# A change to a kernel

A Trainium2 kernel in Tile. Each change is traced through the code before it is run; then its result is given, and at the end why.

## The inputs

From the reference program:

~~~python
D_MODEL = 1024
BATCH = 1
SEQ = 1024
DEPTH = 1
N_MIXERS = 2
EPS = 1e-6
ATT_Q_HEADS = 16
ATT_KV_HEADS = 4
ATT_GROUP = ATT_Q_HEADS // ATT_KV_HEADS
ATT_HEAD_DIM = 64
WINDOW = 128
ATT_BLOCK = 128
REL_BUCKETS = 32
REL_MAX_DIST = 128
RET_HEADS = 4
RET_QK_DIM = D_MODEL // RET_HEADS
RET_V_DIM = 2 * RET_QK_DIM
RET_CHUNK = 128
ROPE_BASE = 10000.0
FFN_HIDDEN = -(-8 * D_MODEL // (3 * 256)) * 256
CHUNK = 64
N_MOD = 6
M_HEADS = 4
M_QK_DIM = 128
M_V_DIM = 256
M_QK_WIDTH = M_HEADS * M_QK_DIM
M_V_WIDTH = M_HEADS * M_V_DIM
CONV_WIDTH = 4
A_HEADS = 8
Q_LORA = 384
KV_LORA = 256
QK_NOPE = 128
QK_ROPE = 64
V_HEAD = 128
A_V_WIDTH = A_HEADS * V_HEAD
ROPE_THETA = 10000.0
Q_BLOCK = 128
N_BRANCHES = 2
IN_SIZES = (M_QK_WIDTH, M_QK_WIDTH, M_V_WIDTH, M_V_WIDTH, M_HEADS, M_HEADS,
            Q_LORA, KV_LORA, QK_ROPE, N_BRANCHES * D_MODEL)
D_IN = sum(IN_SIZES)
IN_SPLIT_POINTS = tuple(sum(IN_SIZES[:i + 1]) for i in range(len(IN_SIZES) - 1))
N_GROUPS = 4
def setup_inputs(seed=0):
    out = dict(first_inputs(seed))
    for name, value in second_inputs(seed + 1).items():
        if name != "x":
            out[name + "_2"] = value
    return out
def setup_inputs(seed=0):
    import zlib
    import numpy as np
    out = dict(_drawn_inputs(seed))
    spreads = {}
    factors = {'att_sink': 64.0,
     'mix_norm_pre': 3.931,
     'mix_norm_post': 2.864,
     'ffn_norm_pre': 2.675,
     'ffn_norm_post': 3.423,
     'mod_b_2': 3.458,
     'norm1_g_2': 8.0,
     'conv_b_2': 8.0,
     'igate_b_2': 64.0,
     'fgate_b_2': 7.545,
     'q_norm_g_2': 8.0,
     'kv_norm_g_2': 8.0,
     'w_uq_2': 3.751,
     'norm2_g_2': 5.39,
     'b_group_2': 7.762,
     'b_router_2': 8.0,
     'final_norm_g_2': 7.517}
    for name, (base, spread) in spreads.items():
        noise = np.random.default_rng([zlib.crc32(name.encode()), seed]).standard_normal(out[name].shape)
        drawn = base * np.exp(spread * noise) if base else spread * noise
        out[name] = __import__('jax').numpy.asarray(drawn.astype(out[name].dtype))
    for name, factor in factors.items():
        out[name] = (out[name] * factor).astype(out[name].dtype)
    return out
~~~

## The kernel

This version passes the check below. Parts that the changes do not touch are left out, as marked.

~~~python
import math
from contextlib import ExitStack
import numpy as np
import concourse.bass as bass
import concourse.tile as tile
from concourse import mybir
from concourse._compat import with_exitstack
F32 = mybir.dt.float32
F32R = mybir.dt.float32r
I32 = mybir.dt.int32
AF = mybir.ActivationFunctionType
OP = mybir.AluOpType
# ... lines 13 to 15 left out
D = 1024
# ... lines 17 to 22 left out
def row_bcast(src, n, parts=128, offset=0):
    return bass.AP(tensor=src.tensor, offset=src.offset + offset, ap=[[0, parts], [1, n]])
class Kernel:
    def __init__(self, ctx, tc, a):
        self.ctx, self.tc, self.nc, self.a = ctx, tc, tc.nc, a
    def consts(self):
        nc, a = self.nc, self.a
        self.const = self.ctx.enter_context(self.tc.tile_pool(name="const", bufs=1))
# ... lines 31 to 35 left out
        self.dram = self.ctx.enter_context(self.tc.tile_pool(name="dram", bufs=1, space=DRAM))
    def pools(self):
        tc, ctx = self.tc, self.ctx
        self.big = ctx.enter_context(tc.tile_pool(name="big", bufs=1))
        self.TL = self.region(3, "TL", F32R)
        self.Y = self.region(1, "Y")
        self.small = ctx.enter_context(tc.tile_pool(name="small", bufs=3))
        self.wp = ctx.enter_context(tc.tile_pool(name="wp", bufs=1))
        self.raw_bufs, self.hl_bufs = 3, 3
        self.k2p = ctx.enter_context(tc.tile_pool(name="k2p", bufs=1))
        self.ps = ctx.enter_context(tc.tile_pool(name="ps", bufs=1, space=PSUM))
    def k4(self, shape, name, dt=F32):
        return self.arena.tile(shape, dt, name=name, tag="k4", bufs=self.k4_bufs)
    def junk(self):
        return self.k2p.tile([128, D], mybir.dt.bfloat16, name="junk", tag="k2", bufs=4)
    def k3(self, shape, name, dt=F32):
        return self.arena.tile(shape, dt, name=name, tag="k3", bufs=8)
    def k2(self, shape, name, dt=F32):
        return self.k2p.tile(shape, dt, name=name, tag="k2", bufs=4)
    def h2(self, shape, name, dt=F32):
        return self.arena.tile(shape, dt, name=name, tag="h2", bufs=8)
    def vx(self, shape, name, dt=F32):
        return self.arena.tile(shape, dt, name=name, tag="vx", bufs=4)
    def region(self, r, name, dt=F32):
        return self.big.tile([128, 8, S], dt, name=name, tag=f"R{r}")
    def pmm(self, shape=(128, 512)):
        return self.ps.tile(list(shape), F32, name="mm", tag="mm", bufs=3)
    def ptp(self, shape=(128, 512)):
        return self.ps.tile(list(shape), F32, name="pt", tag="tp", bufs=2)
    def pss(self, shape=(128, 512)):
        return self.ps.tile(list(shape), F32, name="pss", tag="s", bufs=3)
    def pany(self, shape=(128, 512)):
        self.flip = not getattr(self, "flip", False)
        return self.pmm(shape) if self.flip else self.pss(shape)
# ... lines 70 to 93 left out
    def silu_col(self, cvec, name):
        nc = self.nc
        r = self.k2([8, 128], "crow")
        nc.sync.dma_start(r, cvec.rearrange("o (k p) -> (o k) p", p=128))
        ps = self.ptp()
        nc.tensor.transpose(ps[:, 0:8], r, self.ident[0:8, 0:8])
        out = self.const.tile([128, 8], F32, name=name)
        nc.scalar.activation(out, ps[:, 0:8], AF.Silu)
        return out
    def mod_rows(self, w, j, ccol, out, offset):
        nc = self.nc
        ps = self.pss()
        for k in range(8):
            raw = self.k4([128, D], "mraw")
            nc.sync.dma_start(raw, w[0, k * 128:k * 128 + 128, j * D:j * D + D])
# ... lines 109 to 118 left out
    def sumsq(self, src, junk):
        nc = self.nc
        ss = self.sm("ss", 1)
        nc.scalar.activation(junk, src, AF.Square, accum_out=ss)
        return ss
    def split(self, h, l, src, engine=None):
        self.nc.scalar.activation(h, src, AF.Copy)
        (engine or self.nc.vector).tensor_tensor(l, src, f32(h), op=OP.subtract)
# ... lines 127 to 137 left out
    def raw_unit(self, src, shape=(2, 512)):
        nc = self.nc
        raw = self.wp.tile([128, 1024], F32, name="raw", bufs=self.raw_bufs)
        if not isinstance(src, list):
            src = [src]
        n0 = 0
        raw_v = raw if shape is None else raw[:, :shape[0] * shape[1]].rearrange("p (a b) -> p a b", a=shape[0])
        for s in src:
            if len(src) == 1:
                nc.sync.dma_start(raw_v, s)
            else:
                w = s.shape[-1]
                nc.sync.dma_start(raw_v[:, :, n0:n0 + w], s)
                n0 += w
        return raw
    def wunit(self, src, shape=None, k4=False, dst=None, raw=None):
        n = 1024 if shape is None else shape[0] * shape[1]
        raw = (self.raw_unit(src, shape) if raw is None else raw)[:, :n]
        if dst is not None:
# ... lines 157 to 159 left out
        else:
            h = self.wp.tile([128, 1024], F32R, name="wh", bufs=self.hl_bufs)
            l = self.wp.tile([128, 1024], F32R, name="wl", bufs=self.hl_bufs)
        h, l = h[:, :n], l[:, :n]
        self.split(h, l, raw)
        if shape is not None:
# ... lines 166 to 168 left out
    def mm3(self, ps, triples):
        nc = self.nc
        n = len(triples)
        for i, (ah, al, bh, bl) in enumerate(triples):
            nc.tensor.matmul(ps, ah, bh, start=i == 0, stop=False)
            nc.tensor.matmul(ps, ah, bl, start=False, stop=False)
            nc.tensor.matmul(ps, al, bh, start=False, stop=i == n - 1)
    def mm3_steps(self, ps, triples, per):
        nc = self.nc
        n = len(triples)
        for i, (ah, al, bh, bl) in enumerate(triples):
            nc.tensor.matmul(ps, ah, bh, start=i == 0, stop=False)
            nc.tensor.matmul(ps, ah, bl, start=False, stop=False)
            nc.tensor.matmul(ps, al, bh, start=False, stop=i == n - 1)
            if i % per == per - 1 and i < n - 1:
                yield
# ... lines 185 to 195 stand in the diff
                if k == 0:
# ... lines 197 to 202 stand in the diff
                nc.tensor.matmul(ps[32 * q:32 * q + 32, 0:256], self.one[:, 0:32], acc[:, q * 256:(q + 1) * 256],
                                 start=True, stop=True, tile_position=(0, 32 * q))
            def quad(v):
                t = self.k2([128, 256], "quad")
                nc.sync.dma_start(t, bass.AP(tensor=v.tensor, offset=v.offset, ap=[[256, 4], [0, 32], [1, 256]]))
                return t
            t = self.k2([128, 256], "quad")
            nc.vector.tensor_tensor(t, ps[:, 0:256], quad(b[0, j * D:(j + 1) * D]), op=OP.add)
            if g is not None:
                nc.vector.scalar_tensor_tensor(t, t, g[0], quad(a[g[1]]), op0=OP.add, op1=OP.mult)
            d = self.r[name] = self.dram.tile([1, D], F32, name="r" + name)
            nc.sync.dma_start(d.rearrange("o (q n) -> (o q) n", q=4), t[0:128:32, :])
    def load_cols(self, pool, row, name, n=8):
# ... lines 216 to 218 left out
        ps = self.ptp()
# ... lines 220 to 223 left out
    def block1_attention(self):
# ... lines 225 to 228 left out
        with ExitStack() as ctx:
# ... lines 230 to 235 left out
            self.cc = self.silu_col(a["c"], "cc")
# ... lines 237 to 257 left out
            def x_to_T(half):
# ... lines 259 to 261 left out
                r = self.rstd(ss, 4, 1.0 / D)
# ... lines 263 to 265 left out
                for k in range(8):
                    ps = self.pany()
# ... lines 268 to 271 left out
                    if k % 2 == 0:
                        nc.scalar.activation(t, ps, AF.Copy)
# ... lines 274 to 300 left out
            self.mod_rows(ada_w, 1, self.cc, A1, ab[:, 8:16])
# ... lines 302 to 307 left out
            self.mod_rows(ada_w, 0, self.cc, B1, ab[:, 0:8])
# ... lines 309 to 311 left out
            def project(g, kvu, order, QW=None):
                KH, KL = self.k4([128, S], "KH", F32R), self.k4([128, S], "KL", F32R)
                V = self.arena.tile([128, NT, 64], F32, name="V", tag="v", bufs=2)
                Q = [[None] * 4 for _ in range(2)]
                G[g] = (KH, KL, V, Q)
                for u, half in order:
                    s = slice(half * 512, half * 512 + 512)
                    ps = self.pmm()
                    wh, wl = kvu if u is None else QW[u]
                    yield from self.mm3_steps(ps, [(wh[:, k], wl[:, k], TH[:, k, s], TL[:, k, s])
                                                   for k in range(8)], 3)
                    if u is None:
                        nc.scalar.activation(KH[0:64, s], ps[0:64], AF.Copy)
                        nc.scalar.activation(KH[64:128, s], ps[0:64], AF.Copy)
                        VT = self.k2([64, 512], "VT")
                        nc.scalar.activation(VT, ps[64:128], AF.Copy)
                        for p0 in (0, 64):
                            nc.vector.tensor_tensor(KL[p0:p0 + 64, s], ps[0:64], f32(KH[0:64, s]), op=OP.subtract)
                        if QW is None:
                            QW = q_units(g)
# ... lines 332 to 335 left out
                        nc.scalar.activation(V[:, 4 * half:4 * half + 4], pv, AF.Copy)
# ... lines 337 to 339 left out
                    nc.scalar.activation(qa[0:64], ps[0:64], AF.Copy, scale=0.125)
                    nc.scalar.activation(qb[64:128], ps[64:128], AF.Copy, scale=0.125)
# ... lines 342 to 347 left out
            def scores(g, n, bias):
# ... lines 349 to 376 left out
                for h in range(4):
                    if h == 3:
                        nc.scalar.activation(P[h][:, :w], P[h][:, :w], AF.Copy, scale=den[:, h:h + 1])
# ... lines 380 to 382 left out
            def values(g, n, P):
# ... lines 384 to 386 left out
                for kt in range(k0, k1):
# ... lines 388 to 392 left out
                    nc.scalar.activation(PT, ps, AF.Copy)
# ... lines 394 to 396 left out
                nc.scalar.activation(Y[:, n, 256 * g:256 * g + 256].rearrange("p (a b) -> p a b", a=2),
                                     po, AF.Copy)
            G = {}
            self.r, self.suffix = {}, {"ada": "", "mod": "_2"}
            mods = self.mod_steps("ada", self.cc, (("G1", 2, (0.0, "mix_norm_post")), ("A2", 4, (1.0, "ffn_norm_pre")),
# ... lines 402 to 408 left out
            for n in range(12):
                next(proj)
# ... lines 411 to 414 left out
            for n in range(32):
# ... lines 416 to 424 left out
                for _ in range(STEPS[g][n]):
                    next(proj, None)
                next(mods, None)
                values(g, n, P)
                if g == 3:
                    next(first)
                P = Pn
            for _ in mods:
                pass
            self.wo_raw = [self.raw_unit(self.wo_src(1, k)) for k in range(0, 6, 2)]
            for _ in first:
                pass
# ... lines 437 to 440 left out
    def out_proj(self, i, nh, units):
        TH, TL = self.TH, self.TL
        s = slice(i * 128, i * 128 + 128)
        ps = self.pmm()
        self.mm3(ps, [(TH[:, k, s], TL[:, k, s], units[k // 2][0][:, k % 2], units[k // 2][1][:, k % 2])
                      for k in range(8)])
        self.nc.scalar.activation(self.Y[:, i, nh * 512:nh * 512 + 512], ps, AF.Copy)
    def out_proj_first(self):
        units = [self.wo_unit(0, k) for k in range(0, 6, 2)]
        units.append(self.wo_unit(0, 6, [self.k4([128, D], n, F32R) for n in ("uh", "ul")]))
        for i in range(NT):
            s = slice(i * 128, i * 128 + 128)
            self.split(self.TH[:, :, s], self.TL[:, :, s], self.Y[:, i, :].rearrange("p (k q) -> p k q", k=8))
# ... lines 454 to 457 left out
    def residual_norm(self, i, G, A, xin, xout, xt):
# ... lines 459 to 461 left out
        G, A = view(G), view(A)
# ... lines 463 to 466 left out
        r = self.rstd(ss, 1, 1.0 / D)
# ... lines 468 to 471 left out
        r = self.rstd(ss, 1, 1.0 / D)
        nc.vector.scalar_tensor_tensor(Yi, xt, r, A, op0=OP.mult, op1=OP.mult)
        yield
    def xt_slot(self, i, last=False):
# ... lines 476 to 479 left out
        t = self.wp.tile([128, D], F32, name="xt", tag="raw", bufs=self.raw_bufs) if raw else t4([128, D], "xt")
        return t.rearrange("p (a b) -> p a b", a=2)
    def norms(self, make):
        live = []
        for i in range(NT):
            live.append(make(i))
            for t in live[:-4:-1]:
                next(t, None)
            yield
        for t in live[:-3:-1]:
            next(t)
        yield
        next(live[-1])
        yield
    def bcast(self, row, name):
        t = self.vx([128, D], name)
        self.nc.sync.dma_start(t, row_bcast(row, D))
        return t
    def block_sums(self, B):
        nc, V = self.nc, self.nc.vector
        TH, TL, Y = self.TH, self.TL, self.Y
        two = lambda f, n: [f([128, 2, 512], n, F32R) for _ in range(2)]
# ... lines 502 to 505 left out
        self.T = T = {"00": ([TH[:, k, a] for k in range(4)], [TL[:, k, a] for k in range(4)]),
                      "10": ([TH[:, 4 + k, a] for k in range(4)], [TL[:, 4 + k, a] for k in range(4)]),
                      "11": ([TH[:, 4 + k, b] for k in range(4)], [TL[:, 4 + k, b] for k in range(4)]),
                      "t1": ([TH[:, k, b] for k in range(4)], [TL[:, k, b] for k in range(4)]),
# ... lines 510 to 514 left out
        def low(n, k, t):
            self.split(T[n][0][k], T[n][1][k], t)
        for k in range(4):
            B0, B1 = B[:, k:k + 1], B[:, 4 + k:5 + k]
            t1, t3 = self.k2([128, 512], "t1"), self.k2([128, 512], "t3")
            t2, t4 = self.h2([128, 512], "t2"), self.h2([128, 512], "t4")
# ... lines 521 to 523 left out
            V.scalar_tensor_tensor(t1, p01, B0, x00, op0=OP.add, op1=OP.subtract)
            p11, p10 = transposed(self.pany(), 1, 4 + k), transposed(self.pany(), 0, 4 + k)
            h, l = T["11"][0][k], T["11"][1][k]
            nc.scalar.activation(h, p11, AF.Identity, bias=B1)
            V.scalar_tensor_tensor(t2, p11, B1, t1, op0=OP.add, op1=OP.subtract)
            low("t1", k, t1)
# ... lines 530 to 536 left out
    def left_sums(self, raw, w, s):
        V = self.nc.vector
        a0, a1 = raw[0][:, 0:512], raw[0][:, 512:1024]
        b0, b1 = raw[1][:, 0:512], raw[1][:, 512:1024]
        self.split(w[0], w[1], b1)
        V.tensor_tensor(b1, b0, b1, op=OP.add)
        yield
        V.tensor_tensor(b0, a0, b0, op=OP.subtract)
        V.tensor_tensor(a0, b1, a0, op=OP.subtract)
        yield
        self.split(s[2], s[3], raw[1])
        yield
        V.tensor_tensor(a1, a1, a0, op=OP.subtract)
        self.split(s[0], s[1], raw[0])
        yield
    def left_parts(self, w):
        cut = lambda h, l, n: ([h[:, n * 512 + k * 128:n * 512 + k * 128 + 128] for k in range(4)],
                               [l[:, n * 512 + k * 128:n * 512 + k * 128 + 128] for k in range(4)])
        parts = {"a11": cut(w[0], w[1], 0), "a12": cut(w[0], w[1], 1)}
        if len(w) > 2:
            parts.update(a22=cut(w[2], w[3], 0), s2=cut(w[4], w[5], 0), s4=cut(w[4], w[5], 1),
                         s3=cut(w[6], w[7], 0), s1=cut(w[6], w[7], 1))
        return parts
    def product(self, ps, a, b):
        nc = self.nc
        for k in range(4):
            (ah, al), (bh, bl) = (a[0][k], a[1][k]), (b[0][k], b[1][k])
            nc.tensor.matmul(ps, ah, bh, start=k == 0, stop=False)
            nc.tensor.matmul(ps, ah, bl, start=False, stop=False)
            nc.tensor.matmul(ps, al, bh, start=False, stop=k == 3)
    def block1_ffn(self, dbg=None):
        nc, tc, a = self.nc, self.tc, self.a
        V = nc.vector
        TH, TL, Y = self.TH, self.TL, self.Y
        w_in, w_out = a["ffn_w_in"], a["ffn_w_out"]
        NH = 22
        G1, A2 = self.bcast(self.r["G1"], "G1"), self.bcast(self.r["A2"], "A2")
        B2 = self.load_cols(self.const, self.r["B2"], "B2")
        x1 = self.dram.tile([S, D], F32, name="x1")
        units = [self.wo_unit(1, 0, [self.k4([128, D], n, F32R) for n in ("uh", "ul")], self.wo_raw[0]),
                 self.wo_unit(1, 2, [self.k4([128, D], n, F32R) for n in ("uh", "ul")], self.wo_raw[1]),
                 self.wo_unit(1, 4, [self.vx([128, D], n, F32R) for n in ("uh", "ul")], self.wo_raw[2]),
# ... lines 579 to 582 left out
        for i in range(NT):
            self.out_proj(i, 1, units)
            next(norms)
            if i == 6:
                self.half_to_T(0, B2)
        midd = [self.dram.tile([NH, 128, S], F32, name=n) for n in ("midh", "midl")]
        src = lambda j: [w_in[0, :, c:c + 128].rearrange("(k p) m -> p k m", p=128) for c in (j * 128, (NH + j) * 128)]
        W, TT = {}, {}
        def upper(j, raw):
            W[j] = [self.wp.tile([128, 1024], F32R, name=n, bufs=self.hl_bufs) for n in ("wh", "wl")]
            self.split(W[j][0], W[j][1], raw)
        def prep(j, lone):
            raw = [self.raw_unit(u, (8, 128)) for u in src(j)]
            if not lone:
                upper(j, raw[0])
            yield
            W[j] += [self.k2([128, 512], n, F32R) for n in ("a22h", "a22l")] + [SP[:, j % 2 * 4 + n] for n in range(4)]
            yield from self.left_sums(raw, W[j][2:4], W[j][4:])
        def first_two(j):
            A, T = self.left_parts(W[j]), self.T
            TT[j] = t = {}
            ps = self.pany()
            self.product(ps, A["a11"], T["00"])
            t[0] = self.h2([128, 512], "p1")
            nc.scalar.activation(t[0], ps, AF.Copy)
            yield
            ps = self.pany()
            self.product(ps, A["a12"], T["10"])
            t[2] = self.h2([128, 512], "sa")
            V.tensor_tensor(t[2], ps, t[0], op=OP.add)
            nc.scalar.activation(t[2], t[2], AF.Silu)
        def out(j, half, m):
            s = slice(half * 512, half * 512 + 512)
            h, l = self.h2([128, 512], "mh", F32R), self.h2([128, 512], "ml", F32R)
            self.split(h, l, m)
            for d, t in zip(midd, (h, l)):
                nc.sync.dma_start(d[j, :, s], f32(t))
        def pair(j, early):
            A, T = self.left_parts(W[j]), self.T
            for _ in () if early else first_two(j):
                yield
            t = TT[j]
            def add(dst, src, *ab):
                ps = self.pany()
                self.product(ps, A[ab[0]], T[ab[1]])
                V.tensor_tensor(dst, ps, src, op=OP.add)
                return ps
            yield
            add(t[0], t[0], "s2", "t2")
            yield
            t[1], t[3] = self.h2([128, 512], "u4"), self.h2([128, 512], "c22")
            ps = add(t[1], t[0], "s1", "t1")
            yield
            add(t[0], t[0], "s3", "t3")
            V.tensor_tensor(t[3], ps, t[0], op=OP.add)
            yield
            add(t[0], t[0], "a22", "t4")
            V.tensor_tensor(t[0], t[0], t[2], op=OP.mult)
            out(j, 0, t[0])
            yield
            add(t[1], t[1], "s4", "11")
            nc.scalar.activation(t[1], t[1], AF.Silu)
# ... lines 645 to 678 stand in the diff
        def unit(j, dst):
            U[j] = dst
            self.split(*dst, self.raw_unit(w_out[0, j * 128:(j + 1) * 128, :], None))
        for j in range(5, 8):
            unit(j, wpt())
        OH, OL = self.region(2, "OH", F32R), self.region(3, "OL", F32R)
        for j in range(5):
            unit(j, (OH[:, j], OL[:, j]))
        Y = self.Y = self.region(1, "Y")
        self.x2 = self.dram.tile([S, D], F32, name="x2")
        passes = [list(range(8)), list(range(8, 16)), list(range(16, 22))]
        todo = [(c, i) for c in range(3) for i in range(NT)]
        mts = {}
        def load_mid(c, i):
            p = passes[c]
            mts[c, i] = [f([128, len(p), 128], n, F32R) for f, n in ((self.k4, "mth"), (self.vx, "mtl"))]
            for d, t in zip(midd, mts[c, i]):
# ... lines 696 to 698 left out
        for at, (c, i) in enumerate(todo):
            last = c == 2
            if (c, i) == (1, 6):
                for _ in mods:
                    pass
            if (c, i) == (1, 7):
                G2, A3 = self.bcast(self.r["G2"], "G2"), self.bcast(self.r["A3"], "A3")
                B3 = self.load_cols(self.const, self.r["B3"], "B3")
# ... lines 707 to 709 left out
            pss = [self.pany(), self.pany()]
            order = passes[c] if c else [0, 1, 2, 3, 4, 5, 6, 7]
            for n, j in enumerate(order):
# ... lines 713 to 719 left out
            for nh in range(2):
                q = slice(nh * 512, nh * 512 + 512)
                if c == 0:
                    nc.scalar.activation(Y[:, i, q], pss[nh], AF.Copy)
                else:
                    V.tensor_tensor(Y[:, i, q], Y[:, i, q], pss[nh], op=OP.add)
            if at + 2 < len(todo):
                load_mid(*todo[at + 2])
            if c == 0 and i in (3, 4, 5):
                unit(8 + i - 3, (OH[:, 5 + i - 3], OL[:, 5 + i - 3]))
            if c == 0 and i == 7:
                for j in range(11, 16):
                    unit(j, (OH[:, j - 11], OL[:, j - 11]))
# ... lines 733 to 739 stand in the diff
                    TH, TL = self.TH, self.TL = self.region(2, "TH", F32R), self.region(3, "TL", F32R)
                    norms = self.norms(lambda i: self.residual_norm(
                        i, G2, A3, x1[rows(i), :], self.x2[rows(i), :], self.xt_slot(i, True)))
                next(norms)
                if i == 6:
                    self.half_to_T(0, B3)
        for _ in norms:
            pass
        self.qkd = self.dram.tile([8, 128, S], F32, name="qkd")
        self.convs = [self.conv(m) for m in range(8)]
        first = self.convs[0:3] + [self.gates()]
        for u in first:
            next(u)
        self.half_to_T(1, B3)
        for u in first:
            next(u, None)
    def wcols(self, w, c0, n):
        return self.a[w][0, :, c0:c0 + n].rearrange("(k p) m -> p k m", p=128)
    def kunits(self, w, c0, n, per, k4_from=99, dst=None):
        out = []
        nk = self.a[w].shape[1] // 128
        for u, k in enumerate(range(0, nk, per)):
            m = min(per, nk - k)
            src = self.a[w][0, k * 128:(k + m) * 128, c0:c0 + n].rearrange("(k p) m -> p k m", p=128)
            h, l = self.wunit(src, (m, n), k4=u >= k4_from,
                              dst=None if dst is None else (dst[:, 2 * u], dst[:, 2 * u + 1]))
            out += [(h[:, j], l[:, j]) for j in range(m)]
        return out
    def token_rows(self, ps, i, units):
        s = slice(i * 128, i * 128 + 128)
        self.mm3(ps, [(self.TH[:, k, s], self.TL[:, k, s], units[k][0], units[k][1]) for k in range(8)])
    def col_rows(self, ps, half, u):
        s = slice(half * 512, half * 512 + 512)
        self.mm3(ps, [(u[0][:, k], u[1][:, k], self.TH[:, k, s], self.TL[:, k, s]) for k in range(8)])
    def conv(self, m):
# ... lines 775 to 778 left out
        for half in range(2):
            s = slice(half * 512, half * 512 + 512)
            ps = self.pany()
            self.col_rows(ps, half, u)
            nc.scalar.activation(x[:, s], ps, AF.Copy)
# ... lines 784 to 791 left out
        nc.scalar.activation(o, o, AF.Silu)
        nc.sync.dma_start(self.qkd[m], o)
    def gates(self):
        nc, a = self.nc, self.a
        raw = self.h2([128, 8, 36], "gw")
# ... lines 797 to 799 left out
        gh, gl = self.h2([128, 8, 36], "gwh", F32R), self.h2([128, 8, 36], "gwl", F32R)
        self.split(gh, gl, raw)
# ... lines 802 to 805 left out
        for half in range(2):
            s = slice(half * 512, half * 512 + 512)
            ps = self.pany()
# ... lines 809 to 812 left out
    def block2_proj(self):
        nc, tc, a = self.nc, self.tc, self.a
        dram, const = self.dram, self.const
        W = "w_in_2"
        self.cqd = dram.tile([S, 704], F32, name="cqd")
        self.vd = dram.tile([S, D], F32, name="vd")
        self.od = dram.tile([S, D], F32, name="od")
        self.gd = dram.tile([16, 128, S], F32, name="gd")
        self.ymd = dram.tile([S, D], F32, name="ymd")
        for m in range(3, 8):
            for _ in self.convs[m]:
                pass
# ... lines 825 to 829 left out
        for i in range(NT):
            ps = self.pany((128, 384))
            self.token_rows(ps, i, units)
            cq = self.h2([128, 384], "cq")
            r = self.rstd(self.sumsq(ps, cq), 1, 1.0 / 384)
            nc.scalar.activation(cq, ps, AF.Copy, scale=r)
            nc.sync.dma_start(self.cqd[i * 128:(i + 1) * 128, 0:384], cq)
        units = self.kunits(W, 3464, 320, 3)
        for i in range(NT):
            ps = self.pany((128, 320))
            self.token_rows(ps, i, units)
            ck = self.h2([128, 320], "ck")
            r = self.rstd(self.sumsq(ps[:, 0:256], ck[:, 0:256]), 1, 1.0 / 256)
            nc.scalar.activation(ck[:, 0:256], ps[:, 0:256], AF.Copy, scale=r)
            kr = self.h2([128, 2, 64], "kr")
            nc.scalar.activation(kr[:, 0], ps[:, 256:320], AF.Copy)
            self.rope(ck[:, 256:320], kr[:, 0], kr[:, 1], cs, i, 1)
            nc.sync.dma_start(self.cqd[i * 128:(i + 1) * 128, 384:704], ck)
        self.yd = dram.tile([S, D], F32, name="yd")
        z = self.k4([128, D], "zero")
# ... lines 850 to 852 left out
        for c0, dst, f in ((1024, self.vd, AF.Copy), (2048, self.od, AF.Sigmoid)):
            for nh in range(2):
                units = self.kunits(W, c0 + nh * 512, 512, 2, 3, PU if nh == 0 else None)
                for i in range(NT):
                    ps = self.pany()
# ... lines 858 to 874 left out
        V = nc.vector
        V.scalar_tensor_tensor(T2, T1, -1.0, T1, op0=OP.mult, op1=OP.max)
        nc.scalar.activation(T2, T2, AF.Exp, scale=-1.0)
        V.tensor_scalar(T3, T2, 1.0, None, op0=OP.add)
# ... lines 879 to 881 left out
        V.tensor_tensor(T2, T2, T3, op=OP.mult)
        V.tensor_tensor(T4, T4, T2, op=OP.subtract)
        V.scalar_tensor_tensor(T1, T1, 0.0, T4, op0=OP.min, op1=OP.subtract)
        nc.gpsimd.memset(T3, 1.0)
        nc.gpsimd.memset(T3[:, 0:S:128], 0.0)
        V.tensor_tensor_scan(T2, T3, T1, 0.0, op0=OP.mult, op1=OP.add)
        V.tensor_tensor(LI, LI, T2, op=OP.subtract)
        nc.gpsimd.memset(T3, 0.0)
        V.tensor_copy(T3[:, 128:S:128], T2[:, 127:S - 128:128])
        V.tensor_tensor_scan(T4, T3, LI, 0.0, op0=OP.add, op1=OP.max)
# ... lines 892 to 894 left out
        V.tensor_tensor(T1, T2, T4, op=OP.add)
# ... lines 896 to 903 left out
        ps = self.ptp((128, 8, 2, 4))
# ... lines 905 to 910 left out
    def mlstm(self):
        nc, tc = self.nc, self.tc
        V = nc.vector
# ... lines 914 to 919 left out
        C = self.vx([128, 4, 258], "C")
        vh, vl, Ch, Cl = [self.k4([128, 4, 258], n, F32R) for n in ("vh", "vl", "Ch", "Cl")]
        SDp, qwp, kwp = [self.k4([128, 2, 4, 128], n, F32R) for n in ("SDp", "qwp", "kwp")]
        for c in range(8):
# ... lines 924 to 935 left out
            self.split(vh, vl, v)
            Dm = self.h2([128, 4, 128], "Dm")
# ... lines 938 to 943 left out
            SD = self.h2([128, 4, 128], "SD")
            V.scalar_tensor_tensor(SD, pS, qs, Dm, op0=OP.mult, op1=OP.mult)
            self.split(SDp[:, 0], SDp[:, 1], SD)
            if c > 0:
                qw = self.h2([128, 4, 128], "qw")
                V.scalar_tensor_tensor(qw, qk[:, 0:4], qs, bc[:, 4:8], op0=OP.mult, op1=OP.mult)
                self.split(qwp[:, 0], qwp[:, 1], qw)
            if c < 7:
# ... lines 952 to 954 left out
                kw = self.h2([128, 4, 128], "kw")
                V.tensor_tensor(kw, pk, Dm[:, :, 127:128].to_broadcast([128, 4, 128]), op=OP.mult)
                self.split(kwp[:, 0], kwp[:, 1], kw)
            yield
            for h in range(4):
                pn = self.pany((128, 258))
# ... lines 961 to 963 left out
                self.mm3(pn, terms)
# ... lines 965 to 972 left out
            if c < 7:
                for h in range(4):
                    pC = self.pany((128, 258))
                    self.mm3(pC, [(kwp[:, 0, h], kwp[:, 1, h], vh[:, h], vl[:, h])])
                    if c == 0:
                        V.tensor_copy(C[:, h], pC)
                    else:
                        V.scalar_tensor_tensor(C[:, h], C[:, h], bc[:, 4 + h, 127:128], pC, op0=OP.mult, op1=OP.add)
                self.split(Ch, Cl, C)
            yield
    def block2_mixer(self, dbg=None):
# ... lines 984 to 986 left out
        for m in range(16):
            u = self.wunit(self.wcols("w_in_2", 3784 + m * 128, 128), (8, 128))
            for half in range(2):
                if (m % 2, half) != (1, 1):
                    next(step)
                ps = self.pany()
                self.col_rows(ps, half, u)
                t = self.k2([128, 512], "gt")
                nc.scalar.activation(t, ps, AF.Copy)
                nc.sync.dma_start(self.gd[m, :, half * 512:half * 512 + 512], t)
    def branch_m(self):
# ... lines 998 to 1000 left out
        for half in range(2):
            ys = []
            for i in range(4 * half, 4 * half + 4):
                y = self.k4([128, D], "yt")
# ... lines 1005 to 1007 left out
            for k in range(8):
# ... lines 1009 to 1011 left out
                self.split(TH[:, k, s], TL[:, k, s], ps)
        latents = self.latents()
        for m in range(8):
            u = self.wunit(self.wcols("w_branch_m_2", m * 128, 128), (8, 128))
            for half in range(2):
                next(latents, None)
                s = slice(half * 512, half * 512 + 512)
                g = self.h2([128, 512], "g")
                nc.sync.dma_start(g, self.gd[m, :, s])
                nc.scalar.activation(g, g, AF.Sigmoid)
                ps = self.pany()
# ... lines 1023 to 1025 left out
    def latents(self):
# ... lines 1027 to 1030 left out
        self.CK = [self.vx([128, S], "ck", F32R) for _ in range(4)]
        self.qrd = self.dram.tile([8, 128, S], F32, name="qrd")
        for half in range(2):
# ... lines 1034 to 1039 left out
            for k in range(5):
# ... lines 1041 to 1047 left out
                nc.scalar.activation(h, ps, AF.Copy, scale=g)
# ... lines 1049 to 1052 left out
            for p0 in (0, 64):
                nc.scalar.activation(RC[p0:p0 + 64, 6, s], ps[0:64], AF.Copy)
# ... lines 1055 to 1060 left out
        for k, m in ((0, 2), (2, 1)):
            src = [a["w_uq_2"][0, k * 128:(k + m) * 128, h * 192 + 128:h * 192 + 192]
                   .rearrange("(k p) c -> p k c", p=128) for h in range(8)]
            h, l = self.wunit(src, (m, 512))
            units += [(h[:, j], l[:, j]) for j in range(m)]
        for half in range(2):
            s = slice(half * 512, half * 512 + 512)
            rot = []
            for i in range(4 * half, 4 * half + 4):
                ti = slice(i * 128, i * 128 + 128)
                ps = self.pany()
                self.mm3(ps, [(RC[:, k, ti], RC[:, 3 + k, ti], units[k][0], units[k][1]) for k in range(3)])
                r = self.h2([128, 512], "rot")
# ... lines 1074 to 1077 left out
            for p in range(4):
# ... lines 1079 to 1082 left out
                nc.scalar.activation(q[0:64, 0], ps[0:64], AF.Copy)
                nc.scalar.activation(q[64:128, 1], ps[64:128], AF.Copy)
# ... lines 1085 to 1089 left out
    def mla(self):
        nc, a = self.nc, self.a
        V = nc.vector
# ... lines 1093 to 1096 left out
        pair = {}
        head = {}
        def project(h):
            if h % 2 == 0:
# ... lines 1101 to 1104 left out
                pair[h] = pair[h + 1] = (uq, uk, [self.k4([128, 4, 2, 128], "va", F32R) for _ in range(4)])
            uq, uk, va = pair[h]
# ... lines 1107 to 1111 left out
            for half in range(2):
                s = slice(half * 512, half * 512 + 512)
                ps = self.pmm()
                self.mm3(ps, [(uq[0][:, k, j * 128:j * 128 + 128], uq[1][:, k, j * 128:j * 128 + 128],
                               RC[:, k, s], RC[:, 3 + k, s]) for k in range(3)])
                self.split(QK[:, b, s], QK[:, b + 1, s], ps)
                ps = self.pmm()
                self.mm3(ps, [(uk[0][:, k, j * 256:j * 256 + 128], uk[1][:, k, j * 256:j * 256 + 128],
                               CK[k][:, s], CK[2 + k][:, s]) for k in range(2)])
                self.split(QK[:, b + 2, s], QK[:, b + 3, s], ps)
                yield
            if j == 0:
                vh, vl = [u.rearrange("p k (h c) -> p k h c", h=2)[:, :, :, 128:256] for u in uk]
                for i in range(0, NT, 2):
                    ps = self.pmm((128, 2, 256))
                    for t in range(2):
                        ti = slice((i + t) * 128, (i + t) * 128 + 128)
                        self.mm3(ps[:, t], [(CK[k][:, ti], CK[2 + k][:, ti], vh[:, k], vl[:, k]) for k in range(2)])
                    d = slice(i % 4, i % 4 + 2)
                    self.split(va[i // 4][:, d].rearrange("p a h c -> p (a h c)"),
# ... lines 1132 to 1135 left out
        def scores(h, n):
# ... lines 1137 to 1142 left out
            for j, k0 in enumerate(range(0, nk, 512)):
# ... lines 1144 to 1161 left out
            for j, (ps, w) in enumerate(pss):
                p = self.h2([128, 512], "P")
# ... lines 1164 to 1175 left out
        def values(h, m, PP):
            va = pair[h][2]
            j = h % 2
            po = self.pmm((128, 256))
            for kp in range(m + 1):
# ... lines 1181 to 1186 left out
                self.split(ph.rearrange("p a b -> p (a b)"), pl.rearrange("p a b -> p (a b)"),
# ... lines 1188 to 1194 left out
            nc.scalar.activation(YA[:, h, m * 256:m * 256 + 256], po, AF.Copy)
        for _ in project(0):
            pass
        P = [scores(0, 0), scores(0, 1)]
        for i in range(32):
            h, m = divmod(i, 4)
            if m == 0:
                nxt = project(h + 1) if h < 7 else iter(())
            if m < 3:
                Pn = [scores(h, 2 * m + 2), scores(h, 2 * m + 3)]
                next(nxt, None)
            else:
                for _ in nxt:
                    pass
# ... lines 1209 to 1212 left out
    def merge(self, dbg=None):
        nc, a = self.nc, self.a
        H, L = self.region(1, "YH", F32R), self.region(3, "YL", F32R)
        for k in range(8):
            self.split(H[:, k], L[:, k], self.YA[:, k])
        MH = self.MH = self.region(2, "MH", F32R)
        Gm, A4 = self.k4([128, D], "Gm"), self.k4([128, D], "A4r")
        u3 = [self.k4([128, 1024], n, F32R) for n in ("uh", "ul")]
        ML = self.ML = [f([128, S], "mgl", F32R) for f in [self.vx] * 4 + [self.k4] * 4]
        for m in range(8):
            u = self.wunit(self.wcols("w_branch_a_2", m * 128, 128), (8, 128))
            for half in range(2):
                s = slice(half * 512, half * 512 + 512)
                g, t = self.h2([128, 512], "g"), self.h2([128, 512], "tm")
# ... lines 1227 to 1229 left out
                ps = self.pany()
                self.mm3(ps, [(u[0][:, k], u[1][:, k], H[:, k, s], L[:, k, s]) for k in range(8)])
# ... lines 1232 to 1235 left out
                nc.scalar.activation(mh, gt, AF.Copy)
# ... lines 1237 to 1240 left out
        nc.sync.dma_start(Gm, row_bcast(self.r["Gm"], D))
        B4 = [self.k2([128, 512], "B4r") for _ in range(2)]
        for name, dst in (("A4", [A4[:, 0:512], A4[:, 512:1024]]), ("B4", B4)):
            for m in range(2):
                t = self.k2([128, 512], "mrow")
                nc.sync.dma_start(t, row_bcast(self.r[name], 512, offset=512 * m))
                for n in range(2):
                    nc.scalar.activation(dst[n].rearrange("t (k p) -> t k p", k=4)[:, :, m * 64:m * 64 + 64],
                                         t.rearrange("t (p k) -> t k p", k=8)[:, 4 * n:4 * n + 4], AF.Copy)
        self.A4, self.B4 = [self.load_cols(self.const, self.r[n], n) for n in ("A4", "B4")]
        wr = self.router_setup()
        units = []
        for nh in range(2):
            for k in range(0, 8, 2):
                src = a["w_out_2"][0, k * 128:k * 128 + 256, nh * 512:nh * 512 + 512].rearrange("(k p) m -> p k m", p=128)
# ... lines 1256 to 1299 left out
        ps = self.pss((128, 36))
        for k in range(8):
            nc.tensor.matmul(ps, self.B4[:, k:k + 1].to_broadcast([128, 128]), wr[:, k], start=k == 0, stop=k == 7)
        nc.vector.tensor_tensor(self.rbias, self.rbias, ps, op=OP.add)
# ... lines 1304 to 1324 left out
    def route(self, i, wr, A4, B4):
        nc, V = self.nc, self.nc.vector
# ... lines 1327 to 1347 left out
        V.scalar_tensor_tensor(L, lg, r, self.rbias, op0=OP.mult, op1=OP.add)
        G, E = L[:, 0:4], L[:, 4:36].rearrange("p (g x) -> p g x", g=4)
        gm, gi, gs, ge, gx = tmp(1), tmp(1), tmp(1), tmp(4), tmp(4)
        V.tensor_reduce(gm, G, axis=X, op=OP.max)
        V.tensor_scalar(gx, G, gm, None, op0=OP.subtract)
        nc.scalar.activation(ge, gx, AF.Exp, accum_out=gs)
        V.tensor_tensor(h, h, A4, op=OP.mult)
# ... lines 1355 to 1359 left out
        V.tensor_reduce(gi, gx, axis=X, op=OP.max)
# ... lines 1361 to 1375 left out
        V.tensor_tensor(m[1], m[1], m[0], op=OP.subtract)
        nc.scalar.activation(m[1], m[1], AF.Exp)
        V.scalar_tensor_tensor(d, m[1], 1.0, gs, op0=OP.add, op1=OP.mult)
# ... lines 1379 to 1381 left out
        ps = self.pss((128, 32))
        nc.tensor.matmul(ps, self.tri, cnt, start=True, stop=False)
        nc.tensor.matmul(ps, self.one, self.Cs, start=False, stop=True)
        V.tensor_tensor(self.Cs, self.Cs, cnt, op=OP.add)
        qq, pos = tmp(64).rearrange("p (c x) -> p c x", c=2), self.POS[:, i]
        V.tensor_tensor(qq, ps[:, None, :].to_broadcast([128, 2, 32]), self.OH[:, i], op=OP.mult)
        V.tensor_reduce(pos, qq, axis=X, op=OP.add)
# ... lines 1389 to 1398 left out
    def overflow_tables(self):
        nc, V, const = self.nc, self.nc.vector, self.const
# ... lines 1401 to 1410 left out
        V.tensor_scalar(nov, cs, 128.0, None, op0=OP.is_gt)
# ... lines 1412 to 1414 left out
        V.tensor_tensor(ovs, end, nov, op=OP.subtract)
        q, blk, pm = f("oq", [8, 2]), f("oblk", [8, 2]), f("opm", [8, 2])
        V.tensor_scalar(q, POS, 128.0, None, op0=OP.is_ge)
# ... lines 1418 to 1423 left out
        V.tensor_reduce(blk, t, axis=mybir.AxisListType.X, op=OP.add)
        V.tensor_tensor(blk, blk, q, op=OP.add)
        V.tensor_scalar(q, q, 1.0, None, op0=OP.min)
        V.tensor_tensor(blk, blk, q, op=OP.mult)
        V.tensor_scalar(blk, blk, -1.0, None, op0=OP.add)
        ps = self.pmm((128, 32))
# ... lines 1430 to 1447 left out
        ot, _, ow = self.unpack(ps, 16)
        self.ovd = [self.dram.tile([16, 128], d, name=f"ovd{j}") for j, d in enumerate((I32, F32))]
        pt = self.ptp((128, 2, 128))
        for j, (d, src) in enumerate(zip(self.ovd, (ot, ow))):
# ... lines 1452 to 1465 left out
        V = self.nc.vector
# ... lines 1467 to 1504 left out
        raw = self.free.pop(0)
# ... lines 1506 to 1510 left out
        i, n, raw = unit or self.loaded.pop(0)
# ... lines 1512 to 1532 left out
        ps = self.pss((128, 2, 256))
# ... lines 1534 to 1559 left out
    def experts(self):
        nc, tc = self.nc, self.tc
        wp = lambda n, tag, dt, shape: self.wp.tile([128] + shape, dt, name=n, tag=tag, bufs=3)
# ... lines 1563 to 1596 left out
        for _ in last:
# ... lines 1598 to 1600 left out
        FG, Ge = self.h4, self.k4([128, D], "Ge")
# ... lines 1602 to 1620 left out
        nc, V = self.nc, self.nc.vector
# ... lines 1622 to 1667 left out
    def dump(src=None):
# ... lines 1669 to 1718 left out
~~~

## The check

Each version is built for the chip and then run in the instruction-level simulator with its race detector on. The run must end, and the outputs must be finite and agree with the reference within bounds. A version can fail by a data race, a semaphore race, a deadlock, NaN or inf, wrong values, a read of memory that it has not written, or a refusal by the build. The simulator fills memory that was never written with NaN and refuses most reads of bytes that still belong to an earlier tile. Tile gives a tile its slot at its first write; tiles of one tag take their slots in the order in which the code first writes them, while other ready work may be reordered; a deadlock over slots is found when the kernel is built.

## Change 1, to the kernel above

~~~diff
--- before.py
+++ after.py
@@ -185,11 +185,11 @@
     def all_mods(self, *groups):
         for g in groups:
             yield from self.mod_steps(*g)
-    def mod_steps(self, m, cc, vectors):
+    def mod_steps(self, m, cc, vectors, late=0):
         nc, a = self.nc, self.a
         w, b = a[m + "_w" + self.suffix[m]], a[m + "_b" + self.suffix[m]]
         for name, j, g in vectors:
-            acc = self.k4([128, D], "acc")
+            acc = self.wp.tile([128, D], F32, name="acc", tag="wl", bufs=self.hl_bufs) if late else self.k4([128, D], "acc")
             for k in range(8):
                 raw = self.wp.tile([128, 1024], F32, name="raw", bufs=self.raw_bufs)
                 nc.sync.dma_start(raw, w[0, k * 128:(k + 1) * 128, j * D:(j + 1) * D])
@@ -197,6 +197,8 @@
                     nc.vector.tensor_scalar(acc, raw, cc[:, 0:1], None, op0=OP.mult)
                 else:
                     nc.vector.scalar_tensor_tensor(acc, raw, cc[:, k:k + 1], acc, op0=OP.mult, op1=OP.add)
+                yield
+            for _ in range(late):
                 yield
             ps = self.pany()
             for q in range(4):
@@ -645,34 +647,66 @@
             V.tensor_tensor(t[3], t[3], t[1], op=OP.mult)
             out(j, 1, t[3])
             del W[j], TT[j]
-        EARLY = 3
-        for j in range(EARLY):
-            upper(j, self.raw_unit(src(j)[0], (8, 128)))
+        C = []
+        for u in src(0):
+            C += [self.wp.tile([128, 1024], F32R, name=n, bufs=self.hl_bufs) for n in ("wh", "wl")]
+            self.split(C[-2], C[-1], self.raw_unit(u, (8, 128)))
+        upper(1, self.raw_unit(src(1)[0], (8, 128)))
         self.T = {"00": ([TH[:, k, 0:512] for k in range(4)], [TL[:, k, 0:512] for k in range(4)]),
                   "10": ([TH[:, 4 + k, 0:512] for k in range(4)], [TL[:, 4 + k, 0:512] for k in range(4)])}
-        early = [first_two(j) for j in range(EARLY)]
+        parts = [self.left_parts(C[0:2]), self.left_parts(C[2:4])]
+        kept = []
+        def usual_first():
+            for n, A in enumerate(parts):
+                ps = self.pany()
+                self.product(ps, A["a11"], self.T["00"])
+                p = self.h2([128, 512], "p1")
+                nc.scalar.activation(p, ps, AF.Copy)
+                yield
+                ps = self.pany()
+                self.product(ps, A["a12"], self.T["10"])
+                t = self.h2([128, 512], "c1")
+                V.tensor_tensor(t, ps, p, op=OP.add)
+                kept.extend((p, t))
+                if n == 0:
+                    nc.scalar.activation(t, t, AF.Silu)
+                    yield
+            V.tensor_tensor(t, t, kept[1], op=OP.mult)
+            out(0, 0, t)
+        def usual_second():
+            for A, p in zip(parts, (kept[0], kept[2])):
+                ps = self.pany()
+                self.mm3(ps, [(A[x][0][k], A[x][1][k], self.T[y][0][k], self.T[y][1][k])
+                              for x, y in (("a11", "t1"), ("a12", "11")) for k in range(4)])
+                V.tensor_tensor(p, ps, p, op=OP.add)
+                if p is kept[0]:
+                    nc.scalar.activation(p, p, AF.Silu)
+            V.tensor_tensor(p, p, kept[0], op=OP.mult)
+            out(0, 1, p)
+        f = usual_first()
         for _ in norms:
-            next(early[0], None)
-        for f in early[:2]:
-            for _ in f:
-                pass
+            next(f, None)
+        for _ in f:
+            pass
+        f = first_two(1)
         for k, _ in enumerate(self.block_sums(B2)):
-            if k == 1:
-                for _ in early[2]:
-                    pass
+            next(f, None)
+        usual_second()
         SP = self.region(1, "SP", F32R)
-        for _ in prep(0, True):
+        for _ in prep(1, True):
             pass
-        for j in range(NH):
-            nxt = prep(j + 1, j + 1 < EARLY) if j + 1 < NH else iter(())
-            for _ in pair(j, j < EARLY):
+        cc2 = self.silu_col(a["c_2"], "cc2")
+        mods = self.all_mods(("ada", self.cc, (("G2", 5, (0.0, "ffn_norm_post")),), 3),
+                             ("mod", cc2, (("A3", 1, (1.0, "norm1_g_2")), ("B3", 0, None), ("Gm", 2, None),
+                                           ("A4", 4, (1.0, "norm2_g_2")), ("B4", 3, None), ("Ge", 5, None)), 3))
+        for j in range(1, NH):
+            nxt = prep(j + 1, False) if j + 1 < NH else iter(())
+            for n, _ in enumerate(pair(j, j == 1)):
                 next(nxt, None)
+                if j > 1 and n in (0, 2, 4):
+                    next(mods, None)
             for _ in nxt:
                 pass
-        cc2 = self.silu_col(a["c_2"], "cc2")
-        mods = self.all_mods(("ada", self.cc, (("G2", 5, (0.0, "ffn_norm_post")),)),
-                             ("mod", cc2, (("A3", 1, (1.0, "norm1_g_2")), ("B3", 0, None), ("Gm", 2, None),
-                                           ("A4", 4, (1.0, "norm2_g_2")), ("B4", 3, None), ("Ge", 5, None))))
         wide = lambda f: [f([128, 1024], n, F32R) for n in ("oh", "ol")]
         wpt = lambda: [self.wp.tile([128, 1024], F32R, name=n, bufs=self.hl_bufs) for n in ("wh", "wl")]
         U = {}
@@ -733,7 +767,7 @@
             if c == 1 and i < 6:
                 unit(16 + i, wpt() if i < 3 else wide(self.k4))
             if c < 2:
-                for _ in range(5):
+                for _ in range(2):
                     next(mods, None)
             else:
                 if i == 0:
~~~

### Trace

1. The hunks, in order.
 - `mod_steps` gains `late=0`. When it is set, `acc` comes from `wp` with `tag="wl", bufs=self.hl_bufs` instead of `k4`.
 - After the eight `k` yields there are now `late` more yields before `ps = self.pany()`.
 - In the FFN, j=0 becomes a plain product: C holds two wh and two wl, with `upper(1, ...)` as the third. It touches h2 ("p1", "c1"), pany banks, `out(0, ...)` and `usual_second`.
 - `prep(1, True)` follows. `cc2`/`mods` move ahead of the pair loop with late=3, and the loop runs j=1..21 with `next(mods)` at n in (0, 2, 4) for j>1.
 - In the output passes `range(5)` becomes `range(2)`.

2. Yields per vector. The context line `yield` now stands under `for _ in range(late)`, and the added `yield` closes the k loop. A late vector therefore has 8+3=11 yields. At default late=0 the attention mods still have 8 yields and a k4 `acc`, so their step count is unchanged. Seven late vectors give 77 yields.

3. FFN startup slots. `self.raw_bufs, self.hl_bufs = 3, 3` gives three wh and three wl. C takes two and W[1] the third. Can `upper(2)`, in `prep(2)` during `pair(1)`, get a slot? C is last read in `usual_second()`, which depends on nothing from j=2, so its slots free. This closes.

4. Values for j=0. `usual_first` uses `self.T` "00" and "10", which are the first-half columns. With a11 and a12 as the two halves of K this gives the full K=1024 sum: `p1` plus the second product. The n=0 result passes Silu and the n=1 result is multiplied by `kept[1]`. `kept` holds (p0, t0, p1, t1), but at `V.tensor_tensor(t, t, kept[1])` t is t1, extended only after t0, so kept[1] is t0, the gated half. `usual_second` needs the second-half sum. It gets "t1" from a11 and "11" from a12, plus the retained p = a11·T00. Block sums define t1 = p01+B0−x00, so a11·t1 + a11·x00 = a11·x01, and the sum is right. `p is kept[0]` matches the first trip. This closes.

5. `self.T` is replaced inside `block_sums`, yet `first_two(1)` is advanced in that loop. Its "00" and "10" keys exist in both dictionaries with the same slices, and `A, T = ... self.T` is read at its first next. This closes.

6. The pair loop, j>1. `pair` yields six times: once in `first_two`, then after it, after s2, s1, s3 and `out(j, 0, ...)`. So n=0..5, and mods advance three times per j. For j=2..21 that is 20 x 3 = 60 steps. `prep` has five yields and is exhausted by the drain at the latest.

7. wl slots in the pair loop. At j=2, W[2] and W[3] hold two and `acc` the third. At j=3, `upper(4)` takes the slot W[2] gave up. At a vector change, say next 12 (j=5, n=4), the G2 matmul reads the old `acc`, and the A3 `acc` waits for that read at the latest: W[5]'s wl, last read in `first_two(5)`, may free its slot earlier. The matmul needs only `acc` and a bank, so W[5] and W[6] are not in its way.

8. k2 at next 12. W[5] and W[6] hold two a22 tiles each, filling four slots, and `quad` needs k2. Is this a cycle? The vector's bank `ps` stays held until the add that reads it, which needs the first quad's DMA. Pair 5 still needs only one pany for its "a22" product, and each of pany's two tags has three slots. That product frees two k2 slots: the first quad and `t` fit, and the second quad takes the first quad's slot. At next 23 (j=9, n=2) three panys (s1, s3, a22) are needed beside the held one, over two tags of three. This closes too.

9. State at loop end. 60 = 5 x 11 + 5, so the vectors G2, A3, B3, Gm and A4 are complete. The sixth, B4, has done k=0..4. Its `acc` is live in one wl slot, and k=5..7, three late yields and the matmul remain.

10. Output setup: `for j in range(5, 8): unit(j, wpt())`, where `wpt` takes one wh and one wl each. With the B4 `acc` live, U[5] and U[6] take the other two wl slots. The first write of U[7]'s wl must wait for a release. U[5] and U[6] are read for every token of pass 0, so the nearest candidate is `acc`. Can `acc` be released without U[7]?

11. Trips of the output loop with `range(2)`: i=0 issues nexts 61 and 62 (k=5, 6); i=1 issues 63 and 64 (k=7, late 1); i=2 issues 65 and 66 (late 2, 3); i=3 issues 67, which is where `ps = self.pany()` and the four matmuls reading `acc` occur. The raw tiles for k=5..7 can flow: U[7]'s raw pins one of three slots, and the other two serve. So the additions need not block; the matmul is the question.

12. PSUM order. Each token opens `pss = [self.pany(), self.pany()]`, one "mm" and one "s" because of the flip. Tokens 0..3 come before next 67 in the code, giving four tiles per tag, against `bufs=3` on each. Token 3's tiles need token 0's banks back. Token 0 is evacuated only by `nc.scalar.activation(Y[:, i, q], pss[nh], AF.Copy)` after `order` [0, ..., 7], which includes j=7. The product lines are left out, but passes[0] includes 7 and U[7] is its weight. The modulation bank comes after token 3's tile in its tag, so it cannot be first written earlier, even with other ready work reordered.

13. The cycle: U[7] wl waits for the B4 `acc`; `acc` waits for its matmul's bank; that bank waits for token 3's tile; token 3 waits for token 0's evacuation; token 0 waits for U[7]. Could more wl slots break it? `hl_bufs` is 3 in the printed lines. Could mods advance elsewhere before the units? No printed line does so. The `for _ in mods` at (1, 6) lies later still.

14. Remaining places. 60+16=76 yields after pass 0 and the drain at (1, 6) would put G2 and A3 in DRAM before their use at (1, 7). The `acc` operand is fp32 in an equal-sized slot, the same operand kind as the k4 `acc`, so nothing new in legality appears. Ge's `acc` would also compete for wl, but only after the cycle above.

15. Weighing. The FFN rewrite closes on values and slots. The live B4 `acc` in "wl" across three `wpt()` calls leaves one slot too few, and its release lies behind PSUM tiles that need the third unit. This holds on every schedule that keeps tag order, so the forecast is a slot deadlock, found at the build.

Verdict before the run: it deadlocks (chance of passing: 5 in 100).

### Result

The version deadlocked.

~~~text
DeadlockException: Deadlock detected!
Tile wl_7751 (needed by I-7755, InstTensorTensor from kernel.py::126) is waiting for a slot of tag 'wl' (without tag= or offset=, a tile's tag is its name) of pool 'wp' (bufs=3); all of that tag's slots are held by acc_7524, wl_7739, wl_7745.
Tile mtl_7962 (needed by I-7964, InstDMACopy from kernel.py::730) is waiting for a slot of tag 'vx' of pool 'arena8' (bufs=4); all of that tag's slots are held by mtl_7781, mtl_7785, mtl_7841, mtl_7903.
Tile mth_8227 (needed by I-8229, InstDMACopy from kernel.py::730) is waiting for a slot of tag 'k4' of pool 'arena8' (bufs=8); all of that tag's slots are held by mth_7780, mth_7784, mth_7840, mth_7902, mth_7961, mth_8017, mth_8095, mth_8161.
Tile raw_8099 (needed by I-8100, InstDMACopy from kernel.py::147) is waiting for a slot of tag 'raw' (without tag= or offset=, a tile's tag is its name) of pool 'wp' (bufs=3); all of that tag's slots are held by raw_7752, raw_8037, raw_8040.
Tile pss_7965 (needed by I-7967, InstMatmult from kernel.py::751) is waiting for a slot of tag 's' of pool 'ps' (bufs=3); all of that tag's slots are held by pss_7788, pss_7850, pss_7909.
Tile mm_7966 (needed by I-7970, InstMatmult from kernel.py::751) is waiting for a slot of tag 'mm' (without tag= or offset=, a tile's tag is its name) of pool 'ps' (bufs=3); all of that tag's slots are held by mm_7789, mm_7851, mm_7910.
If the tiles on a line above must be live at the same time, raise bufs= for their tag or give some of them another tag.
  line 1749, in kernel: with tile.TileContext(nc) as tc:
~~~

## Trying a fix

Steps 10 to 13 found it: acc_7524 beside wl_7739 and wl_7745 keeps wl_7751 out of 'wl' (bufs=3). Finishing B4 alone would leave Ge's `acc` competing with resident units, so a repair must finish both vectors before the first `wpt()`.

~~~diff
--- before.py
+++ after.py
@@ -708,4 +708,6 @@
             for _ in nxt:
                 pass
+        for _ in mods:
+            pass
         wide = lambda f: [f([128, 1024], n, F32R) for n in ("oh", "ol")]
         wpt = lambda: [self.wp.tile([128, 1024], F32R, name=n, bufs=self.hl_bufs) for n in ("wh", "wl")]
~~~

The pair loop keeps its 60 steps. The drain issues the remaining 17 yields and the last matmul after all pairs, when no weight or a22 tile has a later reader. Units 5 to 7 then find three free wl slots. The later advances of `mods` become empty. No buffer grows. The remaining risk is a fault in values or races of the rewritten FFN that the deadlock hid; the printed code shows none. Chance of passing: 88 in 100.

The patched version passed the check.

The pass confirms that finishing B4 and Ge before the `wpt()` calls cures the fault; nothing was run on a chip. "a repair must finish both vectors" is too strong: the message also names a larger `bufs=` or another tag, though the printed lines do not show which tag has room during the pair loop. "the last matmul" is four, by `for q in range(4)`, and the drain also issues B4's four. The patch places the last 17 yields ahead of the output passes in the code, where both `range(2)` and the drain at (1, 6) now advance nothing and could go.

## Why change 1 failed

The deciding rule is the message's: when all of a tag's slots are held, one must be released before another tile of that tag is written. Before the change each modulation `acc` came from `k4`, so in the FFN and the output passes "wl" held only weight halves and the three `wpt()` units fitted exactly. The drain restores the room: the last read of every modulation tile in "wl" now stands in the code before the three units, and before the tokens whose banks it had waited for.

On a chip. The build stops while the instructions are being ordered, so no program exists and nothing reaches a chip.

The trace in hindsight. Steps 9 to 13 decided it and hold: the leftover of 60 calls over 11-yield vectors, and a release that lies behind token 3's banks. Step 12 rested partly on left-out product lines, inferred from `order`; the message supports it. Step 14's last point, Ge's `acc` in "wl", also had to be met, and in the patched version Ge finishes before the units. The startup and pair-loop waits of steps 3, 7 and 8 appear in no line of the message, and those lines stand unchanged in the patched version, which passed.

To carry over. When a generator's accumulator shares a tag with tiles that a later phase takes in full, count its yields against the `next` calls made before that phase, and check whether its release lies behind work that needs the missing slot.
